# A change to a kernel

A Trainium2 kernel in raw Bass. Each change is traced through the code before it is run; then its result is given, and at the end why.

## The inputs

From the reference program:

~~~python
D_MODEL = 1024
BATCH = 1
SEQ = 512
DEPTH = 2
CHUNK = 64
Q_BLOCK = 128
MLA_HEADS = 8
MLA_NOPE = 64
MLA_ROPE = 32
MLA_V = 64
Q_LORA = 384
KV_LORA = 256
ROPE_THETA = 10000.0
FOX_HEADS = 8
FOX_HEAD_DIM = 64
CONV_CHANNELS = 512
CONV_WIDTH = 31
FFN_HIDDEN = -(-8 * D_MODEL // (3 * 256)) * 256
N_BRANCHES = 3
RMS_EPS = 1e-6
LN_EPS = 1e-5
IN_SIZES = (
    Q_LORA,
    KV_LORA,
    MLA_ROPE,
    FOX_HEADS * FOX_HEAD_DIM,
    FOX_HEADS * FOX_HEAD_DIM,
    FOX_HEADS * FOX_HEAD_DIM,
    FOX_HEADS,
    2 * CONV_CHANNELS,
    N_BRANCHES * D_MODEL,
)
IN_WIDTH = int(sum(IN_SIZES))
IN_SPLITS = [int(v) for v in np.cumsum(IN_SIZES)[:-1]]
kernel_name = "hybrid_mla_fox_conformer_gated"
~~~

The reference program's inputs, by name, type and shape:

~~~text
x: float32 [1, 512, 1024]
positions: int32 [1, 512]
norm_mix_g: float32 [2, 1024]
w_in: float32 [2, 1024, 6312]
b_gate: float32 [2, 3072]
q_norm_g: float32 [2, 384]
w_uq: float32 [2, 384, 768]
kv_norm_g: float32 [2, 256]
w_ukv: float32 [2, 256, 1024]
b_forget: float32 [2, 8]
dw_kernel: float32 [2, 31, 512]
dw_bias: float32 [2, 512]
conv_ln_g: float32 [2, 512]
conv_ln_b: float32 [2, 512]
w_bo_a: float32 [2, 512, 1024]
w_bo_b: float32 [2, 512, 1024]
w_bo_c: float32 [2, 512, 1024]
w_out: float32 [2, 1024, 1024]
norm_ffn_g: float32 [2, 1024]
w_ffn_gate: float32 [2, 1024, 2816]
w_ffn_up: float32 [2, 1024, 2816]
w_ffn_down: float32 [2, 2816, 1024]
final_norm_g: float32 [1024]
~~~

## The kernel

This version passes the check below. Parts that the changes do not touch are left out, as marked.

~~~python
from contextlib import ExitStack, contextmanager
import numpy as np
import concourse.bass as bass
from concourse import mybir
F32 = mybir.dt.float32
F32R = mybir.dt.float32r
BF16 = mybir.dt.bfloat16
I32 = mybir.dt.int32
ALU = mybir.AluOpType
ACT = mybir.ActivationFunctionType
AX_X = mybir.AxisListType.X
P = 128
DEPTH, D, T = 2, 1024, 512
DT = D // P
TT = T // P
Q_LORA, KV_LORA = 384, 256
NOPE, ROPE, VDIM, HEADS = 64, 32, 64, 8
PAIRS = HEADS // 2
CONV, TAPS = 512, 31
CT = CONV // P
FFN = 2816
FT = FFN // P
THETA = 10000.0
RMS_EPS, LN_EPS = 1e-6, 1e-5
MLA_SCALE = (NOPE + ROPE) ** -0.5
FOX_SCALE = NOPE ** -0.5
CHUNK_MASK = 64
MASKED = -1e30
C_Q = 0
C_KV = C_Q + Q_LORA
C_KR = C_KV + KV_LORA
C_QB = C_KR + ROPE
C_KB = C_QB + HEADS * NOPE
C_VB = C_KB + HEADS * NOPE
C_F = C_VB + HEADS * NOPE
C_CONV = C_F + HEADS
C_GATE = C_CONV + 2 * CONV
IN_WIDTH = C_GATE + 3 * D
PARAMS = (("norm_mix_g", 8), ("norm_ffn_g", 8), ("b_gate", 24), ("q_norm_g", 3), ("kv_norm_g", 2), ("dw_bias", 4),
          ("conv_ln_g", 4), ("conv_ln_b", 4))
R_MIX, R_FFN, R_BG, R_Q, R_KV, R_DWB, R_LNG, R_LNB = (sum(n for _, n in PARAMS[:i]) for i in range(8))
ROWS = sum(n for _, n in PARAMS)
G_ROWS = [DEPTH * sum(n for _, n in PARAMS[:i]) + (DT if i else 0) for i in range(8)]
PARAM_ROWS = DEPTH * ROWS + DT
MISC = 2 * ROPE + HEADS
CONV_CH, LAT_CH, UP_CH, QKV_CH, MERGE_CH, OUT_CH, FFN_CH, DOWN_CH = 8, 8, 8, 12, 48, 8, 44, 24
CHUNKS = CONV_CH + LAT_CH + UP_CH + QKV_CH + MERGE_CH + OUT_CH + FFN_CH + DOWN_CH
TILES = 8 + 6 + 14 + 12 + 48 + 8 + 44 + 8
EVENTS = 8 + 8 + 14 + 12 + 48 + 8 + 44 + 24
EVACS = TILES - 8
BANKS = 4
STEPS = 2 * HEADS * TT
RAW, SPLIT = 4, 2
DOWN_K = (8, 8, 6)
RAW_CREDIT, EVAC_CREDIT, EXP_CREDIT, TURN_CREDIT, O_CREDIT, STD_CREDIT = RAW, BANKS, BANKS, 2, 1, 1
CONV_TAPS = (0, 0, 1, 1, 2, 2, 3, 3)
UP_TAPS = (1, 1, 0, 0, 0, 0, 1, 1)
LN_TURNS = 3
PASS2_TURNS = D // P // 2
SWISH = ((), (0, 1), (2,), (3,))
FEED = ("v0", "q0", "k0", "v1", "q1", "k1", "v2", "q2", "k2", "v3", "q3", "k3", "g0", "g1", "g2", "g3", "g4", "g5")
FEED_STEPS = (4, 3, 3, 4, 3, 4, 3, 4, 3, 3, 4, 3, 4, 3, 4, 3, 4, 3)
FEED_END = [sum(FEED_STEPS[:n + 1]) - 1 for n in range(len(FEED))]
FEED_UNITS = [u for n in FEED_STEPS for u in {3: (3, 3, 2), 4: (2, 2, 2, 2)}[n]] + [3, 3]
GATES_AHEAD = 3
CUM_LOADS = {8: 0, 10: 1, 13: 2, 15: 3}
V_TURN_STEPS = {12: 0, 20: 1, 28: 2, 36: 3}
PASS1 = [(3, c) for c in range(4)] + [(j, c) for j in range(GATES_AHEAD) for c in (2, 3)] + [(j, c) for j in range(4, 8) for c in range(4)]
PASS1_TAPS = [3, 3, 2, 2] + [1] * 6 + [3, 3, 2, 2]
STEP_TAPS = [1 + (g % 3 == 1) if g < 62 else 0 for g in range(64)]
TAP_LIST = [(0, k) for k in range(sum(CONV_TAPS) + sum(UP_TAPS))]
TAP_LIST += [(c, k) for k in range(TAPS) for c in (1, 2, 3, 0) if (c, k) not in TAP_LIST]
STEP_TAPS[61] += CT * TAPS - sum(CONV_TAPS) - sum(UP_TAPS) - sum(PASS1_TAPS) - sum(STEP_TAPS)
assert min(STEP_TAPS) >= 0 and sum(FEED_UNITS) == 8 * len(FEED) + 6 and FEED_END[-1] == 61
P_AT = (0, P, 3 * P, 6 * P)
P_T_STEP = 3 * P
P_T_SIZE = 3 * P_T_STEP + T
CHUNK_LIST = (
    [(1024, None, 1, 1)] * 2 + [(512, None, 1, 1)] * 2 + [(1024, None, 1, 1)] * 2 + [(0, "misc", 1, 2)] * 2
    + [(1024, None, 1, 1)] * 8
    + [(768, None, 2, 3)] * 2 + [(384, None, 1, 3)] * 2 + [(512, None, 2, 2)] * 4
    + [(1024, None, 1, 1)] * 12
    + [(1024, None, 1, 1)] * (2 * GATES_AHEAD) + [(1024 if c < 2 else 512, None, 1, 1) for _, c in PASS1]
    + [(1024, None, 1, 1), (512, None, 1, 1)] * 8
    + [(1024, None, 1, 1)] * 8
# ... lines 86 to 89 left out
RING_COUNTS = [16 * sum(c[3] for c in CHUNK_LIST[i::RAW]) for i in range(RAW)]
SQUARES, FEEDS = 5 + CT + 2 * DT, 5 + CT + DT + DT + FT + DT
LAT_AT = {2: (0, 1), 3: (2,), 4: (3, 4)}
LAST = (len(PASS1) + 16 + 8 + FFN // P * 2 + 8) % BANKS
UP_TILES = (2, 2, 1, 1, 2, 2, 2, 2)
HALVES = [(i + ROPE // 2) % ROPE for i in range(ROPE)]
LAT, CONVS, UP, QKV, MERGE, MERGE2, OUT, FF, DOWN = 0, 8, 16, 24, 36, 68, 84, 92, 136
OWN = 1 + 1 + 4 + 2 + STEPS + DT + 1 + FT
TWO_PI = 2 * np.pi
ROUND = 1.5 * 2.0 ** 23
PI_PARTS = (6.28125, 4058 / 2.0 ** 21, 3.0199160e-7)
PI_DOWN = 3.1415925
def split_views(kind, size, to, of):
    H = ROPE // 2
    if kind == "misc":
        a = of[:, 0:4 * (ROPE + HEADS)].rearrange("p (k c) -> p k c", k=4)
        b = to[:, 0:4 * MISC].rearrange("p (k c) -> p k c", k=4)
        return [(b[:, :, 0:ROPE], a[:, :, 0:ROPE]), (b[:, :, ROPE:ROPE + H], a[:, :, H:ROPE]),
                (b[:, :, ROPE + H:2 * ROPE], a[:, :, 0:H]), (b[:, :, 2 * ROPE:MISC], a[:, :, ROPE:ROPE + HEADS])]
    return [(to[:, 0:size], of[:, 0:size])]
def tile_of(t, j):
    return t[:, bass.ds(j, 1), :].rearrange("p a t -> p (a t)")
class Count:
    def __init__(self, start=0):
        self.n, self.dyn = start, 0
    def add(self, by=1):
        self.n += by
        return self.value
    @property
    def value(self):
        return self.dyn + self.n
@contextmanager
def repeat(eng, times, per):
    with eng.Fori(0, times) as i:
        old = [(c, c.n, c.dyn) for c, _ in per]
        for c, by in per:
            if by:
                c.dyn = c.dyn + i * by
        yield i
        for (c, by), (_, n, _) in zip(per, old):
            assert c.n - n == by, f"a turn adds {c.n - n}, not {by} ({[k for k, (q, _) in enumerate(per) if q is c]})"
        for (c, by), (_, n, dyn) in zip(per, old):
            c.n, c.dyn = n + by * times, dyn
def layers(per):
    for l in range(DEPTH):
        old = [c.n for c, _ in per]
        yield l
        for (c, by), n in zip(per, old):
            assert l == DEPTH - 1 or c.n - n == by, f"a layer adds {c.n - n}, not {by}"
def trunk(nc, dram, out):
    KB = 1024
    base = nc.sbuf_base + (-nc.sbuf_base) % 64
    free = [base]
    def at(name, off, shape, dt=F32):
        return nc.alloc_sbuf_tensor_at(name, shape, dt, offset=off)
    def sb(name, shape, dt=F32):
        size = int(np.prod(shape[1:])) * (2 if dt == BF16 else 4)
        t = at(name, free[0], shape, dt)
        free[0] += size + (-size) % 32
        assert free[0] <= nc.sbuf_usable_end, (name, free[0] - nc.sbuf_usable_end)
        return t
# ... lines 151 to 160 left out
    tmp = [sb(f"tmp{i}", [P, T]) for i in range(4)]
    u_off = free[0]
    u_pad = sb("u_pad", [P, CT, TAPS - 1 + T])
    out_g = [at(f"out_g{i}", u_off + 2 * i * KB, [P, T]) for i in range(4)]
    c_off = free[0]
    c_acc = sb("c_acc", [P, CT, T])
# ... lines 167 to 171 left out
    par = sb("par", [P, ROWS + DT])
    dwk = sb("dwk", [P, CT, DEPTH * TAPS])
    dwk_l = sb("dwk_l", [P, CT, TAPS])
# ... lines 175 to 235 left out
    with ExitStack() as ctx:
        bank = [ctx.enter_context(nc.psum_tensor(f"bank{i}", [P, 512], F32)) for i in range(8)]
        s_bank, t_bank, o_bank, stat_bank = bank[0:4], bank[4:6], bank[6], bank[7]
        def sem(name):
            return ctx.enter_context(nc.semaphore(name))
# ... lines 241 to 272 left out
        mask_zero = sem("mask_zero")
        mask_put = sem("mask_put")
        score_done = sem("score_done")
        max_ready = sem("max_ready")
        exp_done = sem("exp_done")
        norm_done = sem("norm_done")
        turn_done = sem("turn_done")
        turn_out = sem("turn_out")
        pv_done = sem("pv_done")
        o_hi_done = sem("o_hi_done")
        o_lo_done = sem("o_lo_done")
        tap_done = sem("tap_done")
        centred = sem("centred")
        conv_pre = sem("conv_pre")
        conv_out = sem("conv_out")
        y_ready = sem("y_ready")
        ff_ready = sem("ff_ready")
        out_tile = sem("out_tile")
        out_turned = sem("out_turned")
        out_scaled = sem("out_scaled")
        out_copied = sem("out_copied")
        put_done = sem("put_done")
        in_x = sem("in_x")
        in_par = sem("in_par")
        in_dw = sem("in_dw")
# ... lines 298 to 308 left out
        def passed(eng):
            eng.sem_inc(wait_held, 1)
        block = ctx.enter_context(nc.Block())
        @block.sync
        def _(sp):
            n = [0]
            freed = Count()
            def load(*parts):
                slot = n[0] % RAW
                sp.wait_ge(lo_done, freed.add())
                passed(sp)
                for to, src in parts:
                    sp.dma_start(to(raw[slot]), src).then_inc(raw_ready[slot], 16)
                n[0] += 1
            def block_of(w, row, k_tiles, col):
                src = w[bass.ds(row, k_tiles * P), bass.ds(col, P)].rearrange("(k p) c -> p k c", p=P)
                load((lambda r: r[:, 0:k_tiles * P].rearrange("p (k c) -> p k c", k=k_tiles), src))
            def keys(l, pair):
                sp.wait_ge(cum_ready, l + 1)
                sp.wait_ge(score_done, l * STEPS + 8 * (pair + 1))
                sp.dma_start(k_t[NOPE:NOPE + 1, 2 * pair:2 * pair + 2, :],
                             f_sum[2 * ROPE + 2 * pair:2 * ROPE + 2 * pair + 2, :]).then_inc(cum_put[pair], 16)
# ... lines 331 to 355 left out
                def heads_of(w, row, k_tiles, width, col, cols, b):
                    parts = []
                    for k in range(k_tiles):
                        src = w[bass.ds(row + k * P, P), 4 * b * width:(4 * b + 4) * width].rearrange("p (h c) -> p h c", c=width)
                        to = lambda r, k=k: r[:, 4 * cols * k:4 * cols * (k + 1)].rearrange("p (h c) -> p h c", h=4)
                        parts.append((to, src[:, :, col:col + cols]))
                    load(*parts)
# ... lines 363 to 394 left out
                    for e in range(4):
                        for b in range(3):
                            block_of(w_down, l * FFN + 8 * b * P, DOWN_K[b], i * (4 * P) + e * P)
            for t in range(TT):
                sp.wait_ge(out_scaled, t + 1)
                sp.wait_ge(out_copied, TT + t + 1)
                sp.dma_start(out[t * P:(t + 1) * P, :], out_rows[:, t, :]).then_inc(put_done, 16)
            sp.wait_ge(put_done, TT * 16)
        @block.gpsimd
        def _(pool):
            sq, zero, stat = Count(), Count(), Count()
            score, pv, evac, fed, ohi, ol = Count(), Count(), Count(EVAC_CREDIT), Count(DT), Count(O_CREDIT), Count(O_CREDIT)
            own, fz, rt, op = Count(), Count(), Count(), Count()
            def clear(acc):
                nc.gpsimd.memset(acc[:], 0.0).then_inc(acc_zero, 1)
                pool.wait_ge(acc_zero, zero.add())
            def add_square(acc, ring, i):
                pool.wait_ge(sq_ready, sq.add())
                nc.gpsimd.tensor_tensor(acc[:], acc[:], ring[i % 2][:], ALU.add).then_inc(sq_added, 1)
                pool.wait_ge(sq_added, sq.value)
            def pair_low(pair):
                hi_out, lo_out = (oa_hi, ob_hi)[pair // PAIRS], (oa_lo, ob_lo)[pair // PAIRS]
                pool.wait_ge(o_hi_done, ohi.add())
                nc.gpsimd.tensor_tensor(lo_out[:, pair % PAIRS, :], o_raw[:], hi_out[:, pair % PAIRS, :].bitcast(F32),
                                        ALU.subtract).then_inc(o_lo_done, 1)
                pool.wait_ge(o_lo_done, ol.add())
                passed(pool)
            for s, credit in ((lo_done, RAW_CREDIT), (evac_done, EVAC_CREDIT), (exp_done, EXP_CREDIT),
                              (turn_out, TURN_CREDIT), (o_hi_done, O_CREDIT), (o_lo_done, O_CREDIT), (std_ready, STD_CREDIT)):
                pool.sem_inc(s, credit)
            nc.gpsimd.memset(ones[:], 1.0).then_inc(zero_ok, 1)
            nc.gpsimd.memset(eps_t[:, 0:1], RMS_EPS).then_inc(zero_ok, 1)
            nc.gpsimd.memset(eps_t[:, 1:2], LN_EPS).then_inc(zero_ok, 1)
            nc.gpsimd.memset(eps_t[:, 2:3], RMS_EPS / MLA_SCALE ** 2).then_inc(zero_ok, 1)
            nc.gpsimd.memset(u_pad[:, :, 0:TAPS - 1], 0.0).then_inc(zero_ok, 1)
            clear(x_acc)
            for j in range(DT):
                add_square(x_acc, x_sq, j)
            for l in layers([(sq, SQUARES), (zero, 5), (stat, 6), (score, STEPS), (pv, HEADS),
                                      (evac, EVACS), (fed, FEEDS), (ohi, HEADS), (ol, HEADS), (own, 2), (fz, 1), (rt, 2), (op, PAIRS)]):
                pool.wait_ge(stat_done, stat.add())
                passed(pool)
                clear(lat_acc)
                for j in range(3):
                    add_square(lat_acc, lat_sq, j)
                pool.wait_ge(stat_done, stat.add())
                passed(pool)
                clear(lat_acc)
                for j in range(2):
                    add_square(lat_acc, lat_sq, j + 1)
                stat.add()
                F = slice(2 * ROPE, MISC)
                pool.wait_ge(evac_done, evac.add(6))
                passed(pool)
                nc.gpsimd.tensor_scalar(key_a[F, :], misc_t[F, :], b_l[F, :], 0.0, ALU.add, ALU.min).then_inc(forget_m, 1)
                nc.gpsimd.tensor_scalar(misc_t[F, :], misc_t[F, :], b_l[F, :], None, ALU.add).then_inc(pool_own, 1)
                pool.wait_ge(forget_m, fz.add())
                passed(pool)
                nc.gpsimd.tensor_scalar(f_sum[F, :], key_a[F, :], 2.0, None, ALU.mult).then_inc(pool_own, 1)
                pool.wait_ge(pool_own, own.add(2))
                nc.gpsimd.tensor_tensor(f_sum[F, :], f_sum[F, :], misc_t[F, :], ALU.subtract).then_inc(forget_z, 1)
                pool.wait_ge(forget_z, fz.value)
                M = slice(NOPE + ROPE, NOPE + ROPE + TT)
                nc.gpsimd.memset(q_t[M, :, :], 0.0).then_inc(mask_zero, 1)
                nc.gpsimd.memset(k_t[M, :, :], 0.0).then_inc(mask_zero, 1)
                pool.wait_ge(mask_zero, 2 * (l + 1))
                half = ones[M, 0:CHUNK_MASK].unsqueeze(1).broadcast_to([TT, HEADS, CHUNK_MASK])
                for b in range(TT):
                    mine = ident[M, NOPE + ROPE + b:NOPE + ROPE + b + 1]
                    first, second = b * P, b * P + CHUNK_MASK
                    nc.gpsimd.tensor_scalar(q_t[M, :, first:first + CHUNK_MASK], half, mine, None, ALU.mult).then_inc(mask_put, 1)
                    nc.gpsimd.tensor_scalar(k_t[M, :, second:second + CHUNK_MASK], half, mine, MASKED, ALU.mult, ALU.mult).then_inc(mask_put, 1)
                evac.add(CONV_CH + 2)
                for g in range(HEADS):
                    if g % 4 == 0:
                        pool.wait_ge(rope_turned, rt.add())
                    rows = slice(ROPE * (g % 4), ROPE * (g % 4 + 1))
                    nc.gpsimd.tensor_tensor(q_t[NOPE:NOPE + ROPE, g, :], rope_t[rows, g // 4 * 2, :],
                                            rope_t[rows, g // 4 * 2 + 1, :], ALU.add).then_inc(rope_put, 1)
                evac.add(12)
                for pair in range(2 * PAIRS):
                    if pair < PAIRS:
                        pool.wait_ge(score_done, score.add(8))
                        passed(pool)
                        nc.gpsimd.memset(q_t[NOPE:NOPE + 1, 2 * pair:2 * pair + 2, :], 1.0).then_inc(ones_put, 1)
                        pool.wait_ge(ones_put, op.add())
                    if pair:
                        pair_low(pair - 1)
                pair_low(2 * PAIRS - 1)
                score.add(STEPS // 2)
                pool.wait_ge(pv_done, pv.add(HEADS))
                passed(pool)
                clear(ln_acc)
                for j in range(CT):
                    add_square(ln_acc, ln_sq, j)
                stat.add(2)
                pool.wait_ge(feed_lo, fed.add(5 + CT))
                passed(pool)
                clear(x_acc)
                for j in range(DT):
                    add_square(x_acc, x_sq, j)
                pool.wait_ge(stat_done, stat.add())
                passed(pool)
                clear(x_acc)
# ... lines 499 to 503 left out
        def _(act):
# ... lines 505 to 508 left out
            def split(i):
                size, kind, _, dmas = CHUNK_LIST[i % CHUNKS]
                slot = i % RAW
                act.wait_ge(raw_ready[slot], rr[slot].add(16 * dmas))
                act.wait_ge(mm_done, ev.add(CHUNK_LIST[(i - 2) % CHUNKS][2]))
                last = None
                for to, of in split_views(kind, size, w_hi[i % SPLIT], raw[slot]):
                    last = nc.scalar.copy(to, of)
                last.then_inc(hi_done, 1)
            def feed(src, gain, hi, sq, i, first=False):
                nc.scalar.activation(hi, src, ACT.Copy, scale=gain).then_inc(feed_hi, 1)
                if not first:
                    act.wait_ge(sq_added, sqa.value - 1)
                    passed(act)
                sqa.add()
                nc.scalar.activation(sq[i % 2][:], src, ACT.Square).then_inc(sq_ready, 1)
            def root(std, size, eps, scale=1.0):
                act.wait_ge(stat_done, stat.add())
                nc.scalar.activation(std[:], stat_bank[:], ACT.Sqrt, scale=1.0 / (size * scale ** 2),
                                     bias=eps_t[:, eps:eps + 1]).then_inc(std_ready, 1)
            def exp_table():
                nc.scalar.activation(exp_sink[:], eps_t[:, 0:1], ACT.Exp)
            def attention():
                def turn(g):
                    act.wait_ge(turn_done, tn.add())
                    if g % 8 == 0:
                        if g:
                            act.wait_ge(pv_done, pv.value)
                        pv.add()
                    e, q = g % 8 // 4, g % 4
                    to = p_t[e][:, q * P:q * P + (q + 1) * P_T_STEP].rearrange("p (k c) -> p k c", c=P_T_STEP)[:, :, 0:P]
                    nc.scalar.copy(to, t_bank[g % 2][:, 0:(q + 1) * P].rearrange("p (k q) -> p k q", q=P)).then_inc(turn_out, 1)
                def pair_out(pair):
                    hi_out = (oa_hi, ob_hi)[pair // PAIRS]
                    act.wait_ge(pv_done, ohi.add())
                    act.wait_ge(o_lo_done, olo.value)
                    olo.add()
                    nc.scalar.copy(o_raw[:], o_bank[:])
                    nc.scalar.copy(hi_out[:, pair % PAIRS, :], o_bank[:]).then_inc(o_hi_done, 1)
                for g in range(STEPS):
                    pair, s = g // 8, g % 8
# ... lines 550 to 569 left out
            def value_tile(j):
                act.wait_ge(vt_done, vt.add())
                nc.scalar.copy(v_n[:, :, j * P:(j + 1) * P],
                               t_bank[j % 2][:].rearrange("p (t c) -> p t c", t=TT)).then_inc(v_ready, 1)
# ... lines 574 to 596 left out
            for l in layers([(ev, EVENTS), (evac, EVACS), (sqa, SQUARES), (stat, 6), (own, 1), (lr, 5), (mt, EVENTS), (olo, HEADS), (vt, 8),
# ... lines 598 to 692 left out
                def pass2(i, turn=0):
                    for c in range(4):
                        split(MERGE2 + 4 * turn + c + 2)
                        evac.add()
                        e = c // 2
                        if c % 2 == 0:
                            act.wait_ge(evac_done, evac.value)
                            nc.scalar.activation(gate[e][:], tmp[e][:], ACT.Sigmoid,
                                                 bias=par[:, bass.ds(i * 2 + (R_BG + 2 * DT + e), 1)]).then_inc(sig_done, 1)
                        else:
                            act.wait_ge(y_ready, yr.add())
                            nc.scalar.copy(tile_of(y_hi, i * 2 + e), y_sum[e][:]).then_inc(feed_hi, 1)
# ... lines 705 to 713 left out
                def hidden(i, first=False):
                    for c in range(4):
                        split(FF + c + 2)
                        if first and c == 0:
                            root(x_std, D, 0)
                        evac.add()
                        if c % 2 == 0:
                            act.wait_ge(evac_done, evac.value)
                            nc.scalar.activation(tmp[1][:], tmp[0][:], ACT.Sigmoid).then_inc(sig_done, 1)
                        else:
                            act.wait_ge(ff_ready, fr.add())
                            nc.scalar.copy(tile_of(f_hi, i * 2 + c // 2), tmp[2][:]).then_inc(feed_hi, 1)
                hidden(0, True)
                with repeat(act, FT // 2 - 1, [(ev, 4), (evac, 4), (fr, 2), *((r, 16) for r in rr)]) as i:
                    hidden(i + 1)
                for i in range(2):
                    for c in range(12):
# ... lines 731 to 733 left out
                        if c % 3 == 2:
                            act.wait_ge(evac_done, evac.add())
                            j = i * 4 + c // 3
                            if not last:
# ... lines 738 to 743 left out
                        if last and i == 1 and c == 2:
                            act.wait_ge(out_turned, TT)
                            for t in range(TT):
                                nc.scalar.copy(tmp[t][:], bank[TT + t][:]).then_inc(out_copied, 1)
            act.wait_ge(stat_done, stat.add())
            nc.scalar.activation(std_col[:], s_bank[LAST][:, 0:TT], ACT.Sqrt, scale=1.0 / D, bias=eps_t[:, 0:1]).then_inc(std_ready, 1)
# ... lines 750 to 754 left out
        def _(dve):
# ... lines 756 to 759 left out
            def mine(ins):
                ins.then_inc(dve_own, 1)
                dve.wait_ge(dve_own, own.add())
            def mine_later(ins):
                ins.then_inc(dve_own, 1)
                own.add()
            def mine_now():
                dve.wait_ge(dve_own, own.value)
            def split(i):
                size, kind = CHUNK_LIST[i % CHUNKS][:2]
                dve.wait_ge(hi_done, hi.add())
                h, last = w_hi[i % SPLIT], None
                for (to, of), (part, _) in zip(split_views(kind, size, w_lo[i % SPLIT], raw[i % RAW]),
                                               split_views(kind, size, h, raw[i % RAW])):
                    last = nc.vector.tensor_tensor(to, of, part.bitcast(F32), ALU.subtract)
                last.then_inc(lo_done, 1)
            tiles = [0]
            def tile_ready():
                dve.wait_ge(mm_done, mm.add())
                tiles[0] += 1
                return (tiles[0] - 1) % BANKS
            def evacuated(ins):
                ins.then_inc(evac_done, 1)
                out_n.add()
            def evacuated_here():
                dve.wait_ge(evac_done, out_n.value)
            def scaled(to, b, by, rows=slice(0, P), scale=None):
                if scale is None:
                    return nc.vector.tensor_tensor(to, s_bank[b][rows, :], by[rows, :], ALU.mult)
                return nc.vector.scalar_tensor_tensor(to, s_bank[b][rows, :], scale, by[rows, :], ALU.mult, ALU.mult)
            def feed_low(src, gain, h, lo):
                dve.wait_ge(feed_hi, fh.add())
                if gain is None:
                    ins = nc.vector.tensor_tensor(lo, src, h.bitcast(F32), ALU.subtract)
                else:
                    ins = nc.vector.scalar_tensor_tensor(lo, src, gain, h.bitcast(F32), ALU.mult, ALU.subtract)
                ins.then_inc(feed_lo, 1)
            def factor(root_t, to):
                dve.wait_ge(std_ready, std.add())
                nc.vector.reciprocal(to[:], root_t[:]).then_inc(rstd_ready, 1)
                dve.wait_ge(rstd_ready, rst.add())
                passed(dve)
            def part_of_factor(n, root_t, to):
                if n == 0:
                    dve.wait_ge(std_ready, std.add())
                part = slice(n * P, (n + 1) * P)
                ins = nc.vector.reciprocal(to[:, part], root_t[:, part])
                if n == 3:
                    ins.then_inc(rstd_ready, 1)
                    dve.wait_ge(rstd_ready, rst.add())
            last_tile = [None]
            def tap(c, k):
                if taps.n % (CT * TAPS):
                    dve.wait_ge(tap_done, taps.value - (last_tile[0] not in (None, c)))
                last_tile[0] = c
                if k == 0:
                    ins = nc.vector.tensor_scalar(c_acc[:, c, :], u_pad[:, c, 0:T], dwk_l[:, c, 0:1],
                                                  par[:, R_DWB + c:R_DWB + c + 1], ALU.mult, ALU.add)
                else:
                    ins = nc.vector.scalar_tensor_tensor(c_acc[:, c, :], u_pad[:, c, k:k + T], dwk_l[:, c, k:k + 1],
                                                         c_acc[:, c, :], ALU.mult, ALU.add)
                ins.then_inc(tap_done, 1)
                taps.add()
            def attention():
                def normalise(g):
                    q = g % 4
                    dve.wait_ge(exp_done, ex.add())
                    mine(nc.vector.reciprocal(row_inv[:, q:q + 1], row_sum[:, q:q + 1]))
                    p = p_b[:, P_AT[q]:P_AT[q] + (q + 1) * P]
                    nc.vector.tensor_scalar(p, p, row_inv[:, q:q + 1], None, ALU.mult).then_inc(norm_done, 1)
                def put(name):
                    dve.wait_ge(mm_done, mm.add())
                    kind, pair = name[0], int(name[1])
                    if kind == "g":
# ... lines 834 to 888 left out
            def first_split(i):
                dve.wait_ge(hi_done, hi.add())
                nc.vector.tensor_tensor(w_lo[i][:], raw[i][:], w_hi[i][:].bitcast(F32), ALU.subtract).then_inc(lo_done, 1)
            dve.wait_ge(par_ok, 1)
            for j in range(DT + 2):
                if j < DT:
                    dve.wait_ge(x_turned, j + 1)
                    nc.vector.tensor_copy(x_t[:, j, :], s_bank[j % BANKS][:]).then_inc(x_ready, 1)
                if j >= 2:
                    feed_low(x_t[:, j - 2, :], params[:, j - 2:j - 1], h_hi[:, j - 2, :], h_lo[:, j - 2, :])
                if j == 4:
                    first_split(0)
            first_split(1)
            dve.wait_ge(par_ok, 2)
            dve.wait_ge(trig, 2)
            dve.wait_ge(in_bf, 16)
            dve.wait_ge(zero_ok, 5)
            for l in layers([(hi, CHUNKS), (mm, EVENTS), (out_n, EVACS), (own, OWN), (taps, CT * TAPS), (sg, 4 + 4 + 24 + 22),
                                     (fh, FEEDS), (std, 5), (score, STEPS), (ex, STEPS),
                                     (krp, 4), (vt, 8), (fl, 1), (ce, CT), (rst, 5), (stat, 6)]):
                dve.wait_ge(feed_lo, fh.value)
                for (_, rows), g, r in zip(PARAMS, G_ROWS, (R_MIX, R_FFN, R_BG, R_Q, R_KV, R_DWB, R_LNG, R_LNB)):
                    nc.vector.tensor_copy(par[:, r:r + rows], params[:, bass.ds(l * rows + g, rows)])
                nc.vector.tensor_copy(par[:, ROWS:ROWS + DT], params[:, bass.ds(l * DT + DT, DT)])
                nc.vector.tensor_copy(b_l[2 * ROPE:MISC, :], b_f[2 * ROPE:MISC, bass.ds(l, 1)])
                mine(nc.vector.tensor_copy(dwk_l[:], dwk[:, :, bass.ds(l * TAPS, TAPS)]))
                taps_left = iter(TAP_LIST)
                j = 0
                for c in range(LAT_CH):
                    if c == 0:
# ... lines 919 to 931 left out
                F = slice(2 * ROPE, MISC)
                for c in range(CONV_CH):
# ... lines 934 to 936 left out
                    if c % 2 == 1:
                        evacuated_here()
                        dve.wait_ge(sig_done, sg.add())
                        mine(nc.vector.tensor_tensor(u_pad[:, c // 2, TAPS - 1:], tmp[2][:], tmp[1][:], ALU.mult))
                    if c == 0:
# ... lines 942 to 952 left out
                    for j in LAT_AT.get(c, ()):
                        nc.vector.scalar_tensor_tensor(c_raw[:, j, :], c_raw[:, j, :], par[:, R_Q + j:R_Q + j + 1],
                                                       (rstd_q if j < 3 else rstd_kv)[:], ALU.mult, ALU.mult).then_inc(lat_ready, 1)
                    for _ in range(CONV_TAPS[c]):
                        tap(*next(taps_left))
                    if c == 6:
                        dve.wait_ge(forget_l, fl.add())
                        dve.wait_ge(forget_m, fl.value)
                        nc.vector.tensor_tensor_scan(f_sum[F, :], tmp[3][F, :], key_a[F, :], 0.0, ALU.add, ALU.subtract).then_inc(cum_ready, 1)
                for c in range(UP_CH):
                    for m in range(UP_TILES[c]):
# ... lines 964 to 984 left out
                vt.add(4)
                dve.wait_ge(kr_put, krp.add(4))
                attention()
                for m, (j, c) in enumerate(PASS1):
# ... lines 989 to 992 left out
                    else:
                        by = q_t[:, 2 * j + c - 2, :] if j < GATES_AHEAD else gate[c - 2][:]
                        dve.wait_ge(sig_done, sg.add())
                        evacuated(nc.vector.tensor_tensor((y_sum[0], tmp[3])[c - 2][:], s_bank[b][:], by, ALU.mult))
                    if c == 3:
# ... lines 998 to 1097 left out
        def _(pe):
# ... lines 1099 to 1102 left out
            def products(bank_t, rows, slot, cols, m, k_tiles, rhs, k0, first, last, fresh):
                for k in range(k_tiles):
                    w = slice(k * cols + m * P, k * cols + m * P + rows)
                    a, b = rhs(k0 + k)
                    if fresh:
                        pe.wait_ge(feed_lo, fl.value + (k0 + k + 1))
                    for p, (wt, x) in enumerate(((w_hi, a), (w_hi, b), (w_lo, a))):
                        ins = nc.tensor.matmul(bank_t[0:rows, :], wt[slot][:, w], x,
                                               start=first and k == 0 and p == 0, stop=last and k == k_tiles - 1 and p == 2)
                return ins
            def chunk(i, rhs, tiles=1, k_tiles=DT, cols=P, k0=0, first=True, last=True, rows=P, between=None, fresh=False,
                      bank_free=None):
                pe.wait_ge(lo_done, lo.add())
                for m in range(tiles):
                    if first:
                        if bank_free:
                            bank_free(m)
                        else:
                            pe.wait_ge(evac_done, ev.add())
                        nt[0] += 1
                    products(s_bank[(nt[0] - 1) % BANKS], rows, i % SPLIT, cols, m, k_tiles, rhs, k0, first, last,
                             fresh and m == 0).then_inc(mm_done, 1)
                    if between:
                        between(m)
            h = lambda k: (h_hi[:, k, :], h_lo[:, k, :])
            def statistic(src, n_sq):
                pe.wait_ge(sq_added, sqa.add(n_sq))
                pe.wait_ge(std_ready, std.value)
                nc.tensor.matmul(stat_bank[:], ones[:], src[:], start=True, stop=True).then_inc(stat_done, 1)
                std.add()
            def turn_values(j, back, latent=False):
                if latent:
                    pe.wait_ge(evac_act, ea.value - back)
                else:
                    pe.wait_ge(evac_done, ev.value + (EVAC_CREDIT - back))
                if j >= 2:
                    pe.wait_ge(v_ready, vr.value - 1)
                vr.add()
                for t in range(TT):
                    ins = nc.tensor.transpose(t_bank[j % 2][:, t * P:(t + 1) * P], tmp[j % 2][:, t * P:(t + 1) * P], ident[:])
                ins.then_inc(vt_done, 1)
            def attention(l, rhs):
# ... lines 1145 to 1161 left out
                def unit():
                    n, k = units.pop(0)
                    bank_t = stat_bank if n < len(FEED) else s_bank[0]
                    if k == 0:
# ... lines 1166 to 1168 left out
                        if n == len(FEED):
                            pe.wait_ge(exp_done, ex.value + 1)
                        pe.wait_ge(evac_done, fed + min(n, len(FEED) - 1))
                        ev.add()
                    w = slice(k * P, (k + 1) * P)
# ... lines 1174 to 1179 left out
                def turn(g):
                    q = g % 4
                    pe.wait_ge(norm_done, nm.add())
                    pe.wait_ge(turn_out, to.value - 1)
                    to.add()
                    for k in range(q + 1):
                        at_k = P_AT[q] + k * P
                        ins = nc.tensor.transpose(t_bank[g % 2][:, k * P:(k + 1) * P], p_b[:, at_k:at_k + P], ident[:])
                    ins.then_inc(turn_done, 1)
                def turn_fox_values(v):
                    pe.wait_ge(evac_done, fed + FEED.index(f"v{v}") + 1)
                    pe.wait_ge(o_hi_done, pairs_in.value)
                    vr.add()
                    for t in range(TT):
                        ins = nc.tensor.transpose(o_bank[:, t * P:(t + 1) * P], tmp[v % 2][:, t * P:(t + 1) * P], ident[:])
                    ins.then_inc(vt_done, 1)
                def values(pair, ago):
                    pe.wait_ge(o_hi_done, pairs_in.value)
                    pairs_in.add()
                    pe.wait_ge(v_ready, vr.value)
                    pe.wait_ge(turn_out, to.value - ago)
                    for k in range(TT):
                        for e in range(2):
                            head = 2 * (pair % PAIRS) + e
                            ins = nc.tensor.matmul(o_bank[e * VDIM:(e + 1) * VDIM, k * P:T], v_n[:, k, head * VDIM:(head + 1) * VDIM],
                                                   p_t[e][:, k * (P_T_STEP + P):k * P_T_STEP + T], start=(k == 0), stop=True,
                                                   skip_group_check=True)
                    ins.then_inc(pv_done, 1)
                pe.wait_ge(evac_done, ev.value + EVAC_CREDIT)
                pe.wait_ge(evac_act, ea.value - 1)
                pe.wait_ge(rope_put, rp.add(HEADS))
                pe.wait_ge(kr_put, krp.add(4))
                pe.wait_ge(mask_put, 2 * TT * (l + 1))
                logits(0)
# ... lines 1214 to 1239 left out
                for t in range(TT):
                    ins = nc.tensor.transpose(s_bank[j % BANKS][:, t * P:(t + 1) * P], x_rows[:, t, j * P:(j + 1) * P], ident[:])
                ins.then_inc(x_turned, 1)
            pe.wait_ge(in_dw, 16)
            R = DEPTH * TAPS
            for c in range(CT):
                ins = nc.tensor.transpose(t_bank[1][:, c * R:(c + 1) * R], dw_rows[0:R, c * P:(c + 1) * P], ident[0:R, 0:R])
            ins.then_inc(par_turned, 1)
            pe.wait_ge(x_ready, BANKS + 1)
            pe.wait_ge(zero_ok, 1)
            pe.wait_ge(const_ok, 3)
            for l in layers([(lo, CHUNKS), (ev, EVACS), (ea, 8), (fl, FEEDS), (sqa, SQUARES), (std, 5), (ex, STEPS),
                                    (nm, STEPS), (to, STEPS), (pairs_in, HEADS), (vr, 8), (taps, CT * TAPS), (rp, HEADS), (krp, 4), (op, PAIRS)]):
                chunk(0, h, fresh=True)
                fl.add(DT)
                statistic(x_acc, DT)
                chunk(LAT + 1, h)
                chunk(LAT + 2, h, k_tiles=4, last=False)
                chunk(LAT + 3, h, k_tiles=4, k0=4, first=False)
                chunk(LAT + 4, h)
                chunk(LAT + 5, h)
                statistic(lat_acc, 3)
                chunk(LAT + 6, h, k_tiles=4, cols=MISC, rows=MISC, last=False)
                chunk(LAT + 7, h, k_tiles=4, k0=4, cols=MISC, rows=MISC, first=False)
                statistic(lat_acc, 2)
# ... lines 1265 to 1269 left out
                def after_dense(t):
                    pe.wait_ge(evac_done, ev.value + (EVAC_CREDIT - 3 + t))
                    ea.add()
                def after_queries(t):
                    pe.wait_ge(evac_act, ea.value - 3 + t)
                    ev.add()
# ... lines 1276 to 1285 left out
                attention(l, h)
                outs = [lambda k, a=a, b=b: (a[:, k, :], b[:, k, :]) for a, b in ((oa_hi, oa_lo), (ob_hi, ob_lo), (oc_hi, oc_lo))]
                for m, (j, c) in enumerate(PASS1):
                    turn = j - (DT - LN_TURNS) if j >= DT - LN_TURNS else None
                    if m == 0:
                        continue
                    if m < BANKS:
                        pe.wait_ge(exp_done, ex.value + 1 + m)
                    if c == 2:
                        pe.wait_ge(o_lo_done, pairs_in.value)
                    chunk(MERGE + 2 * GATES_AHEAD + m, h if c < 2 else outs[c - 2], k_tiles=DT if c < 2 else PAIRS)
                    if (turn, c) == (0, 0):
                        pe.wait_ge(tap_done, taps.add(CT * TAPS))
                        for k in range(CT):
                            ins = nc.tensor.matmul(stat_bank[:], ones[:], c_acc[:, k, :], start=(k == 0), stop=(k == CT - 1))
                        ins.then_inc(stat_done, 1)
                    if (turn, c) == (1, 0):
                        statistic(ln_acc, CT)
                fl.add(CT)
                with repeat(pe, DT // 2, [(lo, 4), (ev, 4)]):
                    for c in range(4):
                        if c == 1:
                            pe.wait_ge(feed_lo, fl.value)
                        chunk(MERGE2 + c, outs[2] if c % 2 else h, k_tiles=CT if c % 2 else DT)
                y = lambda k: (y_hi[:, k, :], y_lo[:, k, :])
# ... lines 1311 to 1314 left out
                def hidden(first=False):
                    for c in range(4):
                        chunk(FF + c, h, fresh=(first and c == 0))
                        if first and c == 0:
                            fl.add(DT)
                            statistic(x_acc, DT)
# ... lines 1321 to 1324 left out
                def turn_out_tile(j):
                    pe.wait_ge(out_tile, j + 1)
                    if j == 0:
                        pe.wait_ge(std_ready, std.value)
                    if j == 4:
                        pe.wait_ge(out_copied, TT)
                    for t in range(TT):
                        ins = nc.tensor.transpose(bank[TT + t][:, j % 4 * P:(j % 4 + 1) * P], out_g[j % 4][:, t * P:(t + 1) * P], ident[:])
                    ins.then_inc(out_turned, 1)
# ... lines 1334 to 1353 left out
def kernel(**inputs):
# ... lines 1355 to 1378 left out
    for name, a in arrays.items():
        dram[name[3:]] = nc.dram_tensor(name, a.shape, mybir.dt.from_np(a.dtype), kind="ExternalInput").ap()
    out = nc.dram_tensor("out_x", (T, D), F32, kind="ExternalOutput").ap()
# ... lines 1382 to 1385 left out
~~~

## The check

Each version is built for the chip and then run in the instruction-level simulator with its race detector on. The run must end, and the outputs must be finite and agree with the reference within bounds. A version can fail by a data race, a semaphore race, a deadlock, NaN or inf, wrong values, a read of memory that it has not written, or a refusal by the build. The simulator fills memory that was never written with NaN and refuses most reads of bytes that still belong to an earlier tile.

## Change 1, to the kernel above

~~~diff
--- before.py
+++ after.py
@@ -67,10 +67,12 @@
 V_TURN_STEPS = {12: 0, 20: 1, 28: 2, 36: 3}
 PASS1 = [(3, c) for c in range(4)] + [(j, c) for j in range(GATES_AHEAD) for c in (2, 3)] + [(j, c) for j in range(4, 8) for c in range(4)]
 PASS1_TAPS = [3, 3, 2, 2] + [1] * 6 + [3, 3, 2, 2]
-STEP_TAPS = [1 + (g % 3 == 1) if g < 62 else 0 for g in range(64)]
+DVE_TILES, POOL_TILE = 3, 3
+POOL_TAPS = (4, 4, 4, 4, 4, 4, 4, 3)
+STEP_TAPS = [0 if g > 61 else 1 - (g % 5 == 4) for g in range(64)]
 TAP_LIST = [(0, k) for k in range(sum(CONV_TAPS) + sum(UP_TAPS))]
-TAP_LIST += [(c, k) for k in range(TAPS) for c in (1, 2, 3, 0) if (c, k) not in TAP_LIST]
-STEP_TAPS[61] += CT * TAPS - sum(CONV_TAPS) - sum(UP_TAPS) - sum(PASS1_TAPS) - sum(STEP_TAPS)
+TAP_LIST += [(c, k) for k in range(TAPS) for c in (1, 2, 0) if (c, k) not in TAP_LIST]
+STEP_TAPS[61] += DVE_TILES * TAPS - sum(CONV_TAPS) - sum(UP_TAPS) - sum(PASS1_TAPS) - sum(STEP_TAPS)
 assert min(STEP_TAPS) >= 0 and sum(FEED_UNITS) == 8 * len(FEED) + 6 and FEED_END[-1] == 61
 P_AT = (0, P, 3 * P, 6 * P)
 P_T_STEP = 3 * P
@@ -282,6 +284,7 @@
         o_hi_done = sem("o_hi_done")
         o_lo_done = sem("o_lo_done")
         tap_done = sem("tap_done")
+        pool_tap = sem("pool_tap")
         centred = sem("centred")
         conv_pre = sem("conv_pre")
         conv_out = sem("conv_out")
@@ -404,7 +407,7 @@
         def _(pool):
             sq, zero, stat = Count(), Count(), Count()
             score, pv, evac, fed, ohi, ol = Count(), Count(), Count(EVAC_CREDIT), Count(DT), Count(O_CREDIT), Count(O_CREDIT)
-            own, fz, rt, op = Count(), Count(), Count(), Count()
+            own, fz, rt, op, taps = Count(), Count(), Count(), Count(), Count()
             def clear(acc):
                 nc.gpsimd.memset(acc[:], 0.0).then_inc(acc_zero, 1)
                 pool.wait_ge(acc_zero, zero.add())
@@ -419,6 +422,17 @@
                                         ALU.subtract).then_inc(o_lo_done, 1)
                 pool.wait_ge(o_lo_done, ol.add())
                 passed(pool)
+            def tap(k):
+                c = POOL_TILE
+                if k == 0:
+                    ins = nc.gpsimd.tensor_scalar(c_acc[:, c, :], u_pad[:, c, 0:T], dwk_l[:, c, 0:1],
+                                                  par[:, R_DWB + c:R_DWB + c + 1], ALU.mult, ALU.add)
+                else:
+                    pool.wait_ge(pool_tap, taps.value)
+                    ins = nc.gpsimd.scalar_tensor_tensor(c_acc[:, c, :], u_pad[:, c, k:k + T], dwk_l[:, c, k:k + 1],
+                                                         c_acc[:, c, :], ALU.mult, ALU.add)
+                ins.then_inc(pool_tap, 1)
+                taps.add()
             for s, credit in ((lo_done, RAW_CREDIT), (evac_done, EVAC_CREDIT), (exp_done, EXP_CREDIT),
                               (turn_out, TURN_CREDIT), (o_hi_done, O_CREDIT), (o_lo_done, O_CREDIT), (std_ready, STD_CREDIT)):
                 pool.sem_inc(s, credit)
@@ -431,7 +445,7 @@
             for j in range(DT):
                 add_square(x_acc, x_sq, j)
             for l in layers([(sq, SQUARES), (zero, 5), (stat, 6), (score, STEPS), (pv, HEADS),
-                                      (evac, EVACS), (fed, FEEDS), (ohi, HEADS), (ol, HEADS), (own, 2), (fz, 1), (rt, 2), (op, PAIRS)]):
+                                      (evac, EVACS), (fed, FEEDS), (ohi, HEADS), (ol, HEADS), (own, 2), (fz, 1), (rt, 2), (op, PAIRS), (taps, TAPS)]):
                 pool.wait_ge(stat_done, stat.add())
                 passed(pool)
                 clear(lat_acc)
@@ -480,6 +494,8 @@
                         pool.wait_ge(ones_put, op.add())
                     if pair:
                         pair_low(pair - 1)
+                    for _ in range(POOL_TAPS[pair]):
+                        tap(taps.n - l * TAPS)
                 pair_low(2 * PAIRS - 1)
                 score.add(STEPS // 2)
                 pool.wait_ge(pv_done, pv.add(HEADS))
@@ -809,7 +825,7 @@
                     dve.wait_ge(rstd_ready, rst.add())
             last_tile = [None]
             def tap(c, k):
-                if taps.n % (CT * TAPS):
+                if taps.n % (DVE_TILES * TAPS):
                     dve.wait_ge(tap_done, taps.value - (last_tile[0] not in (None, c)))
                 last_tile[0] = c
                 if k == 0:
@@ -903,7 +919,7 @@
             dve.wait_ge(trig, 2)
             dve.wait_ge(in_bf, 16)
             dve.wait_ge(zero_ok, 5)
-            for l in layers([(hi, CHUNKS), (mm, EVENTS), (out_n, EVACS), (own, OWN), (taps, CT * TAPS), (sg, 4 + 4 + 24 + 22),
+            for l in layers([(hi, CHUNKS), (mm, EVENTS), (out_n, EVACS), (own, OWN), (taps, DVE_TILES * TAPS), (sg, 4 + 4 + 24 + 22),
                                      (fh, FEEDS), (std, 5), (score, STEPS), (ex, STEPS),
                                      (krp, 4), (vt, 8), (fl, 1), (ce, CT), (rst, 5), (stat, 6)]):
                 dve.wait_ge(feed_lo, fh.value)
@@ -1249,7 +1265,7 @@
             pe.wait_ge(zero_ok, 1)
             pe.wait_ge(const_ok, 3)
             for l in layers([(lo, CHUNKS), (ev, EVACS), (ea, 8), (fl, FEEDS), (sqa, SQUARES), (std, 5), (ex, STEPS),
-                                    (nm, STEPS), (to, STEPS), (pairs_in, HEADS), (vr, 8), (taps, CT * TAPS), (rp, HEADS), (krp, 4), (op, PAIRS)]):
+                                    (nm, STEPS), (to, STEPS), (pairs_in, HEADS), (vr, 8), (taps, DVE_TILES * TAPS), (rp, HEADS), (krp, 4), (op, PAIRS)]):
                 chunk(0, h, fresh=True)
                 fl.add(DT)
                 statistic(x_acc, DT)
@@ -1295,7 +1311,8 @@
                         pe.wait_ge(o_lo_done, pairs_in.value)
                     chunk(MERGE + 2 * GATES_AHEAD + m, h if c < 2 else outs[c - 2], k_tiles=DT if c < 2 else PAIRS)
                     if (turn, c) == (0, 0):
-                        pe.wait_ge(tap_done, taps.add(CT * TAPS))
+                        pe.wait_ge(tap_done, taps.add(DVE_TILES * TAPS))
+                        pe.wait_ge(pool_tap, (l + 1) * TAPS)
                         for k in range(CT):
                             ins = nc.tensor.matmul(stat_bank[:], ones[:], c_acc[:, k, :], start=(k == 0), stop=(k == CT - 1))
                         ins.then_inc(stat_done, 1)
~~~

### Trace

1. The diff in order:
   - Constants: adds `DVE_TILES, POOL_TILE = 3, 3` and `POOL_TAPS`; recomputes `STEP_TAPS` and `TAP_LIST`, with tile 3 dropped.
   - Semaphores: adds `pool_tap`.
   - Pool: adds a `taps` count.
   - Pool: adds `tap(k)`, which writes `c_acc[:, 3, :]` and reads `u_pad`, `dwk_l` and `par`.
   - Pool: adds `(taps, TAPS)` to the layer list.
   - Pool: calls `tap` after `pair_low(pair - 1)`.
   - DVE: the modulus in `tap` and the layer count become 93.
   - PE: the layer count becomes 93; a wait on `pool_tap` is added before the column-sum matmuls.

2. Does the tap budget still balance? `CONV_TAPS` sums to 12, `UP_TAPS` to 4 and `PASS1_TAPS` to 10 + 6 + 10 = 26. The new `STEP_TAPS` gives 1 for g = 0..61, except g = 4, 9, ..., 59, which are 12 steps; the sum is 50. Then `STEP_TAPS[61] += 93 - 12 - 4 - 26 - 50`, which adds 1, so entry 61 becomes 2. `min(STEP_TAPS)` is 0 and the assertion holds. `TAP_LIST` starts with 16 entries of tile 0 and gains 31 * 3 - 16 = 77, so it has 93. Every listed DVE tap has a place. `POOL_TAPS` is 7 * 4 + 3 = 31, one whole tile.

3. Does the DVE chain remain ordered with three tiles? `dve.wait_ge(tap_done, taps.value - (last_tile[0] not in (None, c)))` leaves at most the newest tap outstanding when the tile changes. For k < 16 the order is 1, 2, 1, 2: tap (1, 5) needs (1, 4), two places back, which is covered. From k = 16 the order is 1, 2, 0, and from k = 17 the needed tap is three back. Over the first 16 taps the tile is the same and the wait is for the full value. In layer 1 the first tap finds 93 % 93 = 0 and skips the wait, and the second waits for 94. The last tap of a layer is (0, 30), and PE waits for 93, then 186. The chain is sound.

4. Does the Pool chain order its own read-modify-write? Tap 0 runs `tensor_scalar` and increments; tap 1 waits for `pool_tap` 1, tap 2 for 2, and tap 30 for 30. In layer 1, `taps.n - l * TAPS` is 31 - 31 = 0, so tap 0 restarts, and the next waits for 32. Each core touches only its own partitions, and the wait orders it in any case. The layer check needs 31 and gets 31.

5. Are the inputs of Pool tap 0 written by then? `pool.wait_ge(score_done, score.add(8))` precedes it. PE issues logits after `pe.wait_ge(evac_done, ev.value + EVAC_CREDIT)` and the `mask_put` wait. On DVE, `mine(nc.vector.tensor_tensor(u_pad[:, c // 2, TAPS - 1:], ...))` waits for its own completion at c = 7, ahead of the UP evacuations that PE waits for. `dwk_l` is written under `mine` at the layer's head. The `par` copies precede that on the same queue, and their results are ordered before the later evacuations. The left 30 columns of `u_pad` are Pool's memset, counted by `zero_ok`, for which DVE waits at 5. All bytes have a writer that is ordered first.

6. Can a later writer overtake Pool's reads? PE runs `pe.wait_ge(pool_tap, (l + 1) * TAPS)`, 31 then 62, before the matmuls over `c_acc` that increment `stat_done`. The layer norm work that uses that statistic follows, as do the next layer's `dwk_l` and `u_pad` writes and `out_g`, which overlays `u_pad`. In layer 1 tap 0 overwrites `c_acc[:, 3, :]` only after that layer's first 8 scores, long after the previous normalisation. The lines of DVE that centre `c_acc` are left out; the statistic they need comes after the wait.

7. Could the added waits form a cycle? A Pool tap waits only for earlier Pool taps. PE's `values` waits for `o_hi_done`, and ACT's `pair_out` for `o_lo_done`, from `pair_low`. At pair 1 Pool runs `pair_low(0)` and then four taps, so `pair_low` is delayed but never blocked by a tap. After pair 7's three taps comes `pair_low(7)`. PE reaches the `pool_tap` wait at PASS1 index 14, which Pool does not need in order to finish its 31 taps. No cycle closes.

8. Semaphore races: `pool_tap` has one incrementing engine and is never cleared; thresholds 31 and 62 are met by one ordered series. PSUM: no Pool operand is there, which matters because the Trainium skill states that GpSimd cannot access PSUM. All operands are SBUF float32 with 128 partitions from 0.

9. Is each new instruction legal on Pool? `nc.gpsimd.tensor_scalar` with two operations and a pointer scalar already has a form there: `nc.gpsimd.tensor_scalar(key_a[F, :], misc_t[F, :], b_l[F, :], 0.0, ALU.add, ALU.min)`. `nc.gpsimd.scalar_tensor_tensor` is new. On DVE that form is used everywhere. On Pool the same shape of arithmetic, 2 * key_a - misc_t, is spelled out as two instructions with a semaphore wait between them: `nc.gpsimd.tensor_scalar(f_sum[F, :], key_a[F, :], 2.0, None, ALU.mult)`, then `pool.wait_ge(pool_own, own.add(2))`, then `tensor_tensor(... ALU.subtract)`. One fused instruction would have replaced both and the wait. This is the shape that code takes when the fused form cannot be had on Pool. The Trainium skill names `scalar_tensor_tensor` among VectorE's instructions; for GpSimd it speaks of `tensor_tensor`, `iota`, `memset` and `tensor_copy`, and does not say whether the fused form is accepted. The question remains open, and the printed code leans against it.

10. Weighing: counts, reads, overwrites and waits all close. The riskiest access for ordering is Pool's update of `c_acc[:, 3, :]` against PE's column sum, closed by `pe.wait_ge(pool_tap, (l + 1) * TAPS)`. The one fault left is the engine of the fused instruction; if it is not allowed, all 60 uses are refused before anything runs. The forecast leans to a refusal by the build, with a pass as a close alternative.

Verdict before the run: the build refuses it (chance of passing: 42 in 100).

### Result

The version was refused by the build.

~~~text
ValueError: I-1177: Engine Pool is invalid for TensorScalarPtr instruction. Must be DVE. A scalar_tensor_tensor runs only on the Vector engine (DVE), and the compiler refuses the program. Use nc.vector.scalar_tensor_tensor
  line 1399, in kernel: trunk(nc, dram, out)
  line 406, in trunk: @block.gpsimd
  line 498, in _: tap(taps.n - l * TAPS)
  line 432, in tap: ins = nc.gpsimd.scalar_tensor_tensor(c_acc[:, c, :], u_pad[:, c, k:k + T], dwk_l[:, c, k:k + 1],
~~~

## Trying a fix

Step 9 doubted the right instruction: I-1177 refuses `nc.gpsimd.scalar_tensor_tensor` at line 432, reached from line 498. Pool needs a multiply, a wait and an add. `tmp[2]` can hold the product, likely idle during attention; each layer then adds 2 * 31 - 1 = 61 to `pool_tap`.

~~~diff
--- before.py
+++ after.py
@@ -430,6 +430,7 @@
                 else:
                     pool.wait_ge(pool_tap, taps.value)
-                    ins = nc.gpsimd.scalar_tensor_tensor(c_acc[:, c, :], u_pad[:, c, k:k + T], dwk_l[:, c, k:k + 1],
-                                                         c_acc[:, c, :], ALU.mult, ALU.add)
+                    nc.gpsimd.tensor_scalar(tmp[2][:], u_pad[:, c, k:k + T], dwk_l[:, c, k:k + 1], None, ALU.mult).then_inc(pool_tap, 1)
+                    pool.wait_ge(pool_tap, taps.add())
+                    ins = nc.gpsimd.tensor_tensor(c_acc[:, c, :], c_acc[:, c, :], tmp[2][:], ALU.add)
                 ins.then_inc(pool_tap, 1)
                 taps.add()
@@ -446,5 +447,5 @@
                 add_square(x_acc, x_sq, j)
             for l in layers([(sq, SQUARES), (zero, 5), (stat, 6), (score, STEPS), (pv, HEADS),
-                                      (evac, EVACS), (fed, FEEDS), (ohi, HEADS), (ol, HEADS), (own, 2), (fz, 1), (rt, 2), (op, PAIRS), (taps, TAPS)]):
+                                      (evac, EVACS), (fed, FEEDS), (ohi, HEADS), (ol, HEADS), (own, 2), (fz, 1), (rt, 2), (op, PAIRS), (taps, 2 * TAPS - 1)]):
                 pool.wait_ge(stat_done, stat.add())
                 passed(pool)
@@ -495,6 +496,6 @@
                     if pair:
                         pair_low(pair - 1)
-                    for _ in range(POOL_TAPS[pair]):
-                        tap(taps.n - l * TAPS)
+                    for k in range(sum(POOL_TAPS[:pair]), sum(POOL_TAPS[:pair + 1])):
+                        tap(k)
                 pair_low(2 * PAIRS - 1)
                 score.add(STEPS // 2)
@@ -1313,5 +1314,5 @@
                     if (turn, c) == (0, 0):
                         pe.wait_ge(tap_done, taps.add(DVE_TILES * TAPS))
-                        pe.wait_ge(pool_tap, (l + 1) * TAPS)
+                        pe.wait_ge(pool_tap, (l + 1) * (2 * TAPS - 1))
                         for k in range(CT):
                             ins = nc.tensor.matmul(stat_bank[:], ones[:], c_acc[:, k, :], start=(k == 0), stop=(k == CT - 1))
~~~

Both replacement forms already run on Pool. Each multiply waits for the previous add, and each add for its multiply; PE waits for 61, then 122. The new risk is `tmp[2]`: the printed convolution reads precede the scores and the printed later uses follow Pool's last tap, but left-out attention lines could touch it. A separate tile could exceed SBUF instead. A pass is favoured. Chance of passing: 71 in 100.

The patched version failed with a data race.

~~~text
RaceCondition: Single-core race (core 0)
WRITE(o_raw_101) without proper synchronization with prior op READ(tmp2_65) which is Pool instruction #56, but this WRITE is only synchronized with Pool instructions through #48.
Prior Instruction I-1187 :  PL TensorTensor wait:S[pool_tap]>=6 out=[dt.float32@c_acc_72_set+1536:[[2048, 128], [1, 512]]] in=[dt.float32@c_acc_72_set+1536:[[2048, 128], [1, 512]], dt.float32@tmp2_65_set:[[512, 128], [1, 512]]] op=AluOpType.add  update:S[pool_tap]++1
Current Instruction I-1972 : ACT TensorCopy wait:S[o_lo_done]>=1 out=[dt.float32@o_raw_101_set:[[512, 128], [1, 512]]] in=[dt.float32@bank6_set:[[512, 128], [1, 512]]] 
~~~

### A second try, on top of the first

The refusal is gone, but the first patch fell short: `tmp[2]` is not idle during attention. The message orders ACT's write of `o_raw` (I-1972) after Pool's read of `tmp2` (I-1187), so the two share bytes. ACT's `pair_out` waits for `o_lo_done` at 1, the credit, which covers Pool only through #48; the tap add is #56. Nothing printed orders that tap against the copy. Pool holds those bytes alone from `pair_low`'s subtraction until `o_lo_done` rises. The repair can run the taps inside that interval: subtract, wait, taps, wait, then raise `o_lo_done`. This needs no other buffer, whose idleness or room would rest on left-out lines. The subtraction now also counts on `pool_tap`: 61 + 8 = 69 per layer.

~~~diff
--- before.py
+++ after.py
@@ -420,5 +420,10 @@
                 pool.wait_ge(o_hi_done, ohi.add())
                 nc.gpsimd.tensor_tensor(lo_out[:, pair % PAIRS, :], o_raw[:], hi_out[:, pair % PAIRS, :].bitcast(F32),
-                                        ALU.subtract).then_inc(o_lo_done, 1)
+                                        ALU.subtract).then_inc(pool_tap, 1)
+                taps.add()
+                for k in range(sum(POOL_TAPS[:pair]), sum(POOL_TAPS[:pair + 1])):
+                    tap(k)
+                pool.wait_ge(pool_tap, taps.value)
+                pool.sem_inc(o_lo_done, 1)
                 pool.wait_ge(o_lo_done, ol.add())
                 passed(pool)
@@ -447,5 +452,5 @@
                 add_square(x_acc, x_sq, j)
             for l in layers([(sq, SQUARES), (zero, 5), (stat, 6), (score, STEPS), (pv, HEADS),
-                                      (evac, EVACS), (fed, FEEDS), (ohi, HEADS), (ol, HEADS), (own, 2), (fz, 1), (rt, 2), (op, PAIRS), (taps, 2 * TAPS - 1)]):
+                                      (evac, EVACS), (fed, FEEDS), (ohi, HEADS), (ol, HEADS), (own, 2), (fz, 1), (rt, 2), (op, PAIRS), (taps, 2 * TAPS - 1 + HEADS)]):
                 pool.wait_ge(stat_done, stat.add())
                 passed(pool)
@@ -496,6 +501,4 @@
                     if pair:
                         pair_low(pair - 1)
-                    for k in range(sum(POOL_TAPS[:pair]), sum(POOL_TAPS[:pair + 1])):
-                        tap(k)
                 pair_low(2 * PAIRS - 1)
                 score.add(STEPS // 2)
@@ -1314,5 +1317,5 @@
                     if (turn, c) == (0, 0):
                         pe.wait_ge(tap_done, taps.add(DVE_TILES * TAPS))
-                        pe.wait_ge(pool_tap, (l + 1) * (2 * TAPS - 1))
+                        pe.wait_ge(pool_tap, (l + 1) * (2 * TAPS - 1 + HEADS))
                         for k in range(CT):
                             ins = nc.tensor.matmul(stat_bank[:], ones[:], c_acc[:, k, :], start=(k == 0), stop=(k == CT - 1))
~~~

ACT may overwrite `o_raw` only after `o_lo_done`, which now follows the last tap's completion, and the first product waits for the subtraction. Pool's taps wait on Pool alone, so `o_lo_done` comes later but no cycle closes. PE waits for 69, then 138. Remaining risks are the `sem_inc` in place of an instruction's increment and aliases in left-out lines; the original handover of `o_raw` makes a pass likely. Chance of passing: 85 in 100.

The patched version passed the check.

The run confirms the cure for the check; nothing was run on a chip. The first try's `tmp[2]` rested on left-out lines. "the credit, which covers Pool only through #48" is false: `pool.sem_inc(s, credit)` runs at Pool's start, so that coverage comes by another chain, likely `rope_put`. The patch gives up overlap: ACT's next `o_raw` copy waits for the taps. The `pool_tap` wait on PE, now implied by `o_lo_done`, was not tested alone.

## Why change 1 failed

The deciding rule comes from the message: a fused multiply and add of this form runs only on the Vector engine, and the compiler refuses it on Pool. Before the change, every tap after k = 0 stood in DVE's `tap` as `nc.vector.scalar_tensor_tensor`, so the engine itself protected it. Tap 0 uses `nc.gpsimd.tensor_scalar` and was built without complaint.

On a chip. The build refuses this version, so no program exists and nothing reaches a chip.

The trace in hindsight. Step 9 decided it, by inference: the passing Pool code spells 2 * key_a - misc_t in two instructions, and the step left the rule itself open. The result settles that doubt.

One claim there is false: "One fused instruction would have replaced both and the wait". `pool.wait_ge(pool_own, own.add(2))` also covers the earlier `misc_t[F, :]` write, so a fused form would still need a wait, for one increment instead of two.

The counts hold: 93 DVE taps, 31 Pool taps, index 14 for the `pool_tap` wait, and 30 * 2 = 60 fused uses. Step 6 rested partly on left-out centring lines. The patched version ran clean with DVE's chain of steps 2 and 3 unchanged. It moved Pool's taps into `pair_low` and raised the thresholds.

To carry over. When a change moves work from the Vector engine to Pool, check each instruction form for being allowed on Pool before checking its ordering; the message here bars scalar_tensor_tensor, while tensor_scalar and tensor_tensor are already used there. When the split form needs scratch, take bytes whose owner the printed waits prove.
